# A change to a kernel

A Trainium2 kernel in raw Bass. Each change is traced through the code before it is run; then its result is given, and at the end why.

## The inputs

From the reference program:

~~~python
D_MODEL = 1024
BATCH = 1
SEQ = 256
DEPTH = 2
CHUNK = 64
Q_BLOCK = 128
EPS = 1e-6
FOX_HEAD_DIM = 64
FOX_WIDTH = D_MODEL // 4
FOX_HEADS = FOX_WIDTH // FOX_HEAD_DIM
HGRN_KEY_DIM = 128
HGRN_WIDTH = D_MODEL // 2
HGRN_HEADS = HGRN_WIDTH // 128
HGRN_VAL_DIM = HGRN_WIDTH // HGRN_HEADS
HGRN_FORGET_DIM = HGRN_HEADS * HGRN_KEY_DIM
S5_WIDTH = D_MODEL // 4
S5_GROUP = 16
S5_GROUPS = S5_WIDTH // S5_GROUP
S5_STATE = 64
MIX_WIDTH = FOX_WIDTH + HGRN_WIDTH + S5_WIDTH
D_FF = 2816
IN_SIZES = [FOX_WIDTH, FOX_WIDTH, FOX_WIDTH, FOX_HEADS,
            HGRN_FORGET_DIM, HGRN_FORGET_DIM, HGRN_WIDTH, HGRN_WIDTH,
            S5_WIDTH]
IN_WIDTH = sum(IN_SIZES)
IN_SPLITS = [int(v) for v in np.cumsum(IN_SIZES)[:-1]]
kernel_name = "hybrid_fox_hgrn2_s5_macaron"
~~~

The reference program's inputs, by name, type and shape:

~~~text
x: float32 [1, 256, 1024]
ffn1_norm: float32 [2, 1024]
ffn1_w_gate: float32 [2, 1024, 2816]
ffn1_w_up: float32 [2, 1024, 2816]
ffn1_w_down: float32 [2, 2816, 1024]
mix_norm: float32 [2, 1024]
w_in: float32 [2, 1024, 3076]
fox_f_bias: float32 [2, 4]
fox_q_gain: float32 [2, 64]
fox_k_gain: float32 [2, 64]
hgrn_lb: float32 [2, 512]
hgrn_o_gain: float32 [2, 512]
s5_lambda_re: float32 [2, 16, 64]
s5_lambda_im: float32 [2, 16, 64]
s5_log_step: float32 [2, 16]
s5_B_re: float32 [2, 16, 64, 16]
s5_B_im: float32 [2, 16, 64, 16]
s5_C_re: float32 [2, 16, 16, 64]
s5_C_im: float32 [2, 16, 16, 64]
s5_D: float32 [2, 256]
s5_glu_w: float32 [2, 256, 256]
s5_glu_b: float32 [2, 256]
w_out: float32 [2, 1024, 1024]
ffn2_norm: float32 [2, 1024]
ffn2_w_gate: float32 [2, 1024, 2816]
ffn2_w_up: float32 [2, 1024, 2816]
ffn2_w_down: float32 [2, 2816, 1024]
~~~

## The kernel

This version passes the check below. Parts that the changes do not touch are left out, as marked.

~~~python
from contextlib import ExitStack
import numpy as np
import concourse.bass as bass
from concourse import mybir
F32 = mybir.dt.float32
F32R = mybir.dt.float32r
U8 = mybir.dt.uint8
ALU = mybir.AluOpType
ACT = mybir.ActivationFunctionType
AX = mybir.AxisListType
P = 128
DEPTH = 2
T = 256
D = 1024
KT = D // P
FF = 2816
ITERS = FF // 256
FOX_HEADS, FOX_DIM = 4, 64
HEADS = 4
GROUPS, GROUP, STATE = 16, 16, 64
S5_TILES = GROUPS * STATE // P
CHUNK = 64
LAG = 4
NC = T // LAG
EPS = 1e-6
FFN_UNITS = 3 * ITERS
IN_UNITS = 12
OUT_UNITS = 4
UNITS = 2 * FFN_UNITS + IN_UNITS + OUT_UNITS
SPLIT_UNITS = 2 * FFN_UNITS
RING = 3
AHEAD = 2
VISITS = UNITS // RING
COLS = {}
_at = 0
for _name, _n in [("gain_mix", KT), ("gain_ffn2", KT), ("gain_next", KT), ("lam_re", S5_TILES),
                  ("lam_im", S5_TILES), ("log_step", S5_TILES), ("lb_logit", 2 * HEADS), ("later_layer", 1),
                  ("o_gain", HEADS), ("skip", 2), ("glu_b", 2), ("q_gain", 1), ("k_gain", 1), ("f_bias", 1),
                  ("w_forget", KT * FOX_HEADS), ("b_re", 2 * P), ("b_im", 2 * P),
                  ("c_re", S5_TILES * 32), ("c_im", S5_TILES * 32), ("glu_w", 512),
                  ("row_re", 2 * P), ("row_im", 2 * P), ("row_step", 2 * P), ("bt_re", S5_TILES * 32),
                  ("bt_im", S5_TILES * 32)]:
    COLS[_name] = (_at, _n)
    _at += _n
NPAR = _at
LEVELS = [1, 2, 4, 8, 16, 32, 64]
NLEV = len(LEVELS)
NSTEP = NLEV + 2
TWO_PI = 2.0 * np.pi
PI_A = 6.28125
PI_B = float(np.float32(np.round((TWO_PI - PI_A) * 2.0 ** 22) / 2.0 ** 22))
PI_C = float(np.float32(TWO_PI - PI_A - PI_B))
ROUND = 1.5 * 2.0 ** 23
SCALARS = [-2.0, 1.0, 0.0]
class Steps:
    def __init__(self, engine, sem, layer, per_layer):
        self.engine, self.sem, self.base, self.per_layer, self.n = engine, sem, layer * per_layer, per_layer, 0
    def mark(self, instruction):
        self.n += 1
        return instruction.then_inc(self.sem, 1)
    def wait(self):
        if self.n:
            self.engine.wait_ge(self.sem, self.base + self.n)
    def close(self):
        assert self.n == self.per_layer, f"{self.n} steps in a layer, not {self.per_layer}"
DVE_STEPS = 67
POOL_STEPS = 70
def build(nc, xT, stream, params, gain0, consts, masks, out):
    ctx = ExitStack()
    with ctx:
        def sb(name, shape, dt=F32, where=ctx):
            return where.enter_context(nc.sbuf_tensor(name, shape, dt))
        def sem(name):
            return ctx.enter_context(nc.semaphore(name))
# ... lines 75 to 80 left out
        rstd = sb("rstd", [P, T])
# ... lines 82 to 92 left out
        rows = sb("rows", [P, 8, 2 * P])
# ... lines 94 to 119 left out
        key = sb("key", [P, HEADS, T])
# ... lines 121 to 124 left out
        attn = sb("attn", [P, 2 * HEADS, P])
        attn_x = sb("attn_x", [P, HEADS, P])
        v_b = sb("v_b", [P, 2, 512])
        osq = orms[:, 0, :, :].rearrange("p h t -> p (h t)")
        orn = orms[:, 1, :, :].rearrange("p h t -> p (h t)")
        u = sb("u", [P, 2, T])
        s5a = rows[:, 0:4, :].rearrange("p a (j c) -> p (a j) c", j=4).rearrange("p (j a) c -> p j a c", a=2)
        s5b = rows[:, 4:8, :].rearrange("p a (j c) -> p (a j) c", j=4).rearrange("p (j a) c -> p j a c", a=2)
        xs = sb("xs", [P, S5_TILES, 2, NC + 1])
        y = trig_tmp[:, 0:4, :].rearrange("p (a b) t -> p a (b t)", a=2)
        z = trig_tmp[:, 4:8, :].rearrange("p (a b) t -> p a (b t)", a=2)
        bg = sb("bg", [P, HEADS, T])
        fqk = sb("fqk", [P, 2, 2, T])
        fsq = sb("fsq", [P, 2, 2 * T])
        fv = sb("fv", [P, 2, 256])
        fl = sb("fl", [4, 4, T])
        fox_out = fsq[:, 0, :].rearrange("p (a t) -> p a t", a=2)
        s5_out = cos[:, :, :].rearrange("p (m j) c -> p m (j c)", m=2)
        sc = sb("sc", [P, FOX_HEADS, 384])
        raw.append(rows[:, :, :].rearrange("p a t -> p (a t)"))
        pT = w_lag[:, :, :, :].rearrange("p a b c -> p (a b c)")
        fst = sb("fst", [P, 4, 8])
        ps = ctx.enter_context(nc.psum_tensor("ps", [P, 8 * 512], F32))
        def bank(b, n=1):
            return ps[:, b * 512:(b + n) * 512]
        def out_bank(n):
            return bank((n + 2) % 4)
        ident = con[:, 0:P]
        def head_row(hd, n):
            return ident[0:4, hd:hd + 1].broadcast_to([4, n])
        ones = con[:, P:2 * P]
        halves = con[:, 2 * P:3 * P]
        cmask = con[:, 3 * P:3 * P + 384]
        carry = con[:, 3 * P + 384:3 * P + 384 + T]
        def scalar(value, shape):
            at = 3 * P + 384 + T + SCALARS.index(value)
            col = con[:, at:at + 1]
            for _ in shape[2:]:
                col = col.unsqueeze(1)
            return col.broadcast_to(shape)
        def prm(name, a=0, n=None):
            at, size = COLS[name]
            return par[:, at + a:at + (size if n is None else a + n)]
        hgrn_out = ring[:, :, :, :].rearrange("p (h j) a c -> p h (j a c)", h=HEADS)
        raw_loaded = [sem(f"raw_loaded{s}") for s in range(4)]
# ... lines 170 to 231 left out
        af_ln = sem("af_ln")
        cum_ready = sem("cum_ready")
# ... lines 234 to 256 left out
            def load(n, slot):
                sp.dma_start(raw[slot][:, :], stream[bass.ds(n, 1), :, :].rearrange("o p c -> p (o c)")
                             ).then_inc(raw_loaded[slot], 16)
            def load_split(n, at, slot):
                sp.wait_ge(hi_written, n + 1)
                sp.wait_ge(lo_written, n + 1)
                load(at, slot)
# ... lines 264 to 297 left out
        def _(pool):
# ... lines 299 to 305 left out
            pool.dma_start(trig_tmp[:, 0:NLEV, :], masks).then_inc(consts_loaded, 16)
            def sum_squares(norm, first=False):
                for m in range(1, KT):
                    pool.wait_ge(sq_ready, norm * KT + m + 1)
                    if m == 1:
                        if not first:
                            pool.wait_ge(sums_done, norm)
                        a = sq[:, 0, :]
                    else:
                        pool.wait_ge(sumsq_added, norm * 7 + m - 1)
                        a = sumsq[:, :]
                    pool.tensor_tensor(sumsq[:, :], a, sq[:, m % 4, :], ALU.add).then_inc(sumsq_added, 1)
            sum_squares(0, first=True)
            with pool.Fori(0, DEPTH) as l:
# ... lines 320 to 324 left out
                def squared(r):
                    pc, psn = rot[:, r, 0, :], rot[:, r, 1, :]
                    qc, qs = rot[:, 1 - r, 0, :], rot[:, 1 - r, 1, :]
                    t1 = s5s[:, 11, :]
                    steps.wait()
                    steps.mark(pool.tensor_tensor(qc, pc, pc, ALU.mult))
                    pool.tensor_tensor(t1, psn, psn, ALU.mult)
                    steps.mark(pool.tensor_tensor(qs, pc, psn, ALU.mult))
                    steps.wait()
                    steps.mark(pool.tensor_tensor(qc, qc, t1, ALU.subtract))
                    steps.mark(pool.tensor_tensor(qs, qs, qs, ALU.add))
# ... lines 336 to 422 left out
        def _(e):
            def square(norm, m, first=False):
                if not first or m >= 4:
                    e.wait_ge(sumsq_added, norm * 7 + (m - 4 if m > 5 else 1 if m >= 4 else 0))
                e.activation(sq[:, m % 4, :], x[:, m, :], ACT.Square).then_inc(sq_ready, 1)
            def boundary(norm, hi_at, wait_x, gain):
                for m in range(KT):
                    wait_x(m)
                    if hi_at is None:
                        e.activation(h[:, m, :], x[:, m, :], ACT.Copy, scale=gain[:, m:m + 1]
                                     ).then_inc(h_ready, 1)
                    else:
                        e.activation(xg_hi[:, m, :], x[:, m, :], ACT.Copy, scale=gain[:, m:m + 1]
                                     ).then_inc(xg_hi_ready, 1)
                    square(norm, m)
            def split_hi(n, visit, slot):
                e.wait_ge(raw_loaded[slot], (visit + 1) * 16)
                e.wait_ge(units_done, n + 1)
                e.activation(hi[slot][:, :], raw[slot][:, :], ACT.Copy).then_inc(hi_written, 1)
            def ffn_start(n0, v0, norm, rstd_step):
                split_hi(n0 + 2, v0, 2)
                e.wait_ge(sums_done, norm + 1)
                e.activation(ln_ms[:, :], bank(7)[:, 0:T], ACT.Ln, scale=1.0 / D, bias=eps[:, :]
                             ).then_inc(rstd_steps, 1)
                e.wait_ge(rstd_steps, rstd_step)
                e.activation(rstd[:, :], ln_ms[:, :], ACT.Exp, scale=-0.5).then_inc(rstd_ready, 1)
                split_hi(n0 + 3, v0 + 1, 0)
            def ffn_steps(f, n0, v0, ahead, between=lambda: None, later=lambda: None):
                def gated(i, odd, after_silu=lambda: None, first=False):
                    e.wait_ge(gate_scaled, f * ITERS + i + 1)
                    e.activation(silu[:, :, :], gate[:, :, :], ACT.Silu).then_inc(silu_done, 1)
                    after_silu()
                    e.wait_ge(act_ready, f * ITERS + i + 1)
                    if not first:
                        e.wait_ge(units_done, n0 + i * 3 - 1 + RING)
                    e.activation(act_hi[odd][:, :, :], act[:, :, :], ACT.Copy).then_inc(act_hi_ready, 1)
                def split_three(i, first=False):
                    if not first:
                        split_hi(n0 + i * 3 + 5, v0 + i + 1, 2)
                    split_hi(n0 + i * 3 + 6, v0 + i + 2, 0)
                    split_hi(n0 + i * 3 + 7, v0 + i + 2, 1)
# ... lines 464 to 491 left out
            with e.Fori(0, DEPTH) as l:
# ... lines 493 to 496 left out
                def parameters():
                    e.wait_ge(par_loaded, l * 16 + 16)
                    e.activation(rows[:, 7, :], prm("row_step"), ACT.Exp)
                    e.activation(s5s[:, 0, :], prm("log_step"), ACT.Exp).then_inc(s5_dt, 1)
                    e.wait_ge(s5_args, l * 2 + 1)
                    e.activation(mag[:, :], s5s[:, 1, :], ACT.Exp).then_inc(s5_funs, 1)
                    e.activation(lbs[:, 2:4, :], lbs[:, 0:2, :], ACT.Exp).then_inc(s5_funs, 1)
                    e.wait_ge(s5_args, l * 2 + 2)
                    e.activation(s5s[:, 4, :], s5s[:, 3, :], ACT.Sin).then_inc(s5_funs, 1)
                    e.activation(s5s[:, 5, :], s5s[:, 3, :], ACT.Sin, scale=0.5).then_inc(s5_funs, 1)
                def row_functions():
                    e.wait_ge(row_args, l + 1)
                    e.activation(rows[:, 0, :], rows[:, 0, :], ACT.Exp).then_inc(row_funs, 1)
                    e.activation(rows[:, 2, :], rows[:, 1, :], ACT.Sin).then_inc(row_funs, 1)
                    e.activation(rows[:, 3, :], rows[:, 1, :], ACT.Sin, scale=0.5).then_inc(row_funs, 1)
                ffn_steps(l * 2, l * SPLIT_UNITS, l * VISITS, False, parameters, row_functions)
                def wait_x1(m):
                    e.wait_ge(x_ready, l * 24 + m + 1)
                boundary(l * 3 + 1, None, wait_x1, prm("gain_mix"))
                e.wait_ge(sums_done, l * 3 + 2)
                e.activation(ln_ms[:, :], bank(7)[:, 0:T], ACT.Ln, scale=1.0 / D, bias=eps[:, :]).then_inc(rstd_steps, 1)
                e.activation(rstd_tok[:, 2:4], bank(7)[:, T:T + 2], ACT.Ln, scale=1.0 / D, bias=eps[:, :]
                             ).then_inc(rstd_steps, 1)
# ... lines 520 to 522 left out
                e.activation(lag_out[:, :], bank(6)[:, 0:192], ACT.Copy).then_inc(lag_ready, 1)
                e.activation(rstd[:, :], ln_ms[:, :], ACT.Exp, scale=-0.5).then_inc(rstd_ready, 1)
                e.wait_ge(proj_dve, l * 9 + 3)
                e.activation(key[:, :, :], bf[:, :, :], ACT.Sigmoid).then_inc(bf_sig, 1)
                def values(n, dst):
                    e.wait_ge(rstd_ready, l * 3 + 2)
                    e.wait_ge(in_used, l * IN_UNITS + n + 1)
                    for t in range(2):
                        e.activation(dst(t), bank(4 + n % 2)[:, t * 256:(t + 1) * 256], ACT.Copy,
                                     scale=rstd_tok[:, t:t + 1]).then_inc(proj_act, 1)
                def fox_norm(w):
                    e.wait_ge(proj_dve, l * 9 + 6 + w)
                    e.activation(fsq[:, w, :], fqk[:, w, :, :].rearrange("p a t -> p (a t)"), ACT.Square
                                 ).then_inc(fsq_ready, 1)
                def fox_rms():
                    for w in range(2):
                        e.wait_ge(fsum_done, l * 2 + w + 1)
                        e.activation(fsq[:, w, :], bank(6 + w), ACT.Ln, scale=1.0 / FOX_DIM, bias=eps[:, :]
                                     ).then_inc(fln, 1)
                    for w in range(2):
                        e.wait_ge(fln, l * 2 + w + 1)
                        e.activation(fsq[:, w, :], fsq[:, w, :], ACT.Exp, scale=-0.5).then_inc(frn_ready, 1)
                def fox_exp(t):
                    e.wait_ge(max_ready, l * 2 + 2 - t)
                    for hd in range(FOX_HEADS):
                        part = sc[:, hd, 0:P] if t == 0 else sc[:, hd, P:384]
                        e.activation(part, part, ACT.Exp, bias=fst[:, 1, t * 4 + hd:t * 4 + hd + 1],
                                     accum_out=fst[:, 2, t * 4 + hd:t * 4 + hd + 1]).then_inc(exp_done, 1)
                pT_heads = pT.rearrange("p (h c) -> p h c", c=384)
                e.wait_ge(y_ready, l + 1)
                e.activation(z, y, ACT.Gelu_apprx_tanh).then_inc(z_ready, 1)
                e.wait_ge(glu_done, l + 1)
                for m in range(2):
                    last = e.activation(y[:, m, :], bank(7)[:, m * T:(m + 1) * T], ACT.Sigmoid,
                                        bias=prm("glu_b", m, 1))
                last.then_inc(sg_ready, 1)
                fox_norm(0)
                fox_norm(1)
                e.wait_ge(af_abs, l + 1)
                e.activation(fl[:, 1, :], fl[:, 1, :], ACT.Exp, scale=-1.0).then_inc(af_exp, 1)
                e.wait_ge(af_exp, l + 1)
                e.activation(fl[:, 1, :], fl[:, 1, :], ACT.Ln, bias=ones[0:4, 0:1]).then_inc(af_ln, 1)
                values(7, lambda t: v_b[:, t, 0:256])
                fox_rms()
                values(8, lambda t: v_b[:, t, 256:512])
                fox_exp(1)
                values(9, lambda t: fv[:, t, :])
                fox_exp(0)
                e.wait_ge(pt_done, l * 2 + 1)
                e.activation(pT_heads[:, 0:2, P:384], bank(6).rearrange("p (h c) -> p h c", c=T), ACT.Copy
                             ).then_inc(pt_act, 1)
                e.wait_ge(o_done, l + 1)
                e.activation(osq[:, :], bank(0, 2), ACT.Square).then_inc(osq_ready, 1)
                e.wait_ge(pt_done, l * 2 + 2)
                e.activation(pT_heads[:, :, 0:P], bank(6).rearrange("p (h c) -> p h c", c=P), ACT.Copy
                             ).then_inc(pt_act, 1)
                e.wait_ge(osum_done, l + 1)
                e.activation(orn[:, :], bank(2, 2), ACT.Ln, scale=1.0 / P, bias=eps[:, :]).then_inc(oln, 1)
                e.wait_ge(oln, l + 1)
                e.activation(osq[:, :], orn[:, :], ACT.Exp, scale=-0.5).then_inc(orn_ready, 1)
# ... lines 583 to 588 left out
                def wait_x2(m):
                    e.wait_ge(x_ready, l * 24 + 8 + m + 1)
                boundary(l * 3 + 2, l * 2 + 1, wait_x2, prm("gain_ffn2"))
                ffn_start(l * SPLIT_UNITS + FFN_UNITS, l * VISITS + 16, l * 3 + 2, l * 4 + 4)
                ffn_steps(l * 2 + 1, l * SPLIT_UNITS + FFN_UNITS, l * VISITS + 16, True)
                def wait_x3(m):
                    e.wait_ge(x_ready, l * 24 + 16 + m + 1)
                boundary(l * 3 + 3, l * 2 + 2, wait_x3, prm("gain_next"))
        @block.tensor
        def _(pe):
            def three(acc, w_hi, w_lo, a_hi, a_lo, start, stop):
                pe.matmul(acc, w_hi, a_hi, start=start, stop=False, skip_group_check=True)
                pe.matmul(acc, w_hi, a_lo, start=False, stop=False, skip_group_check=True)
                return pe.matmul(acc, w_lo, a_hi, start=False, stop=stop, skip_group_check=True)
            def down_acc(m):
                return bank(m // 2)[:, (m % 2) * T:(m % 2 + 1) * T]
            def row_sums(norm, tokens):
                pe.wait_ge(consts_loaded, 32)
                pe.wait_ge(sumsq_added, norm * 7 + 7)
                last = pe.matmul(bank(7)[:, 0:T], ones, sumsq[:, :], start=True, stop=True)
                if tokens:
                    for t in range(2):
                        last = pe.matmul(bank(7)[:, T + t:T + t + 1], sumsq[:, t * P:(t + 1) * P], ones[:, 0:1],
                                         start=True, stop=True, skip_group_check=True)
                last.then_inc(sums_done, 1)
# ... lines 614 to 629 left out
                def gate_up(half, n, slot, b, first):
                    pe.wait_ge(lo_written, n + 1 + RING)
                    for m in range(2):
                        for k in range(KT):
                            w = k * 256 + m * P
                            last = three(bank(b + m)[:, half * T:(half + 1) * T], hi[slot][:, w:w + P],
                                         lo[slot][:, w:w + P], xg_hi[:, k, :], xg_lo[:, k, :],
                                         k == 0, k == KT - 1)
                    last.then_inc(units_done, 1)
# ... lines 639 to 667 left out
            with pe.Fori(0, DEPTH) as l:
                ffn(l * 2, l * SPLIT_UNITS, l * 3)
                dve_units = [0, 1, 2, 3, 4, 5, 6, 10, 11]
                def unit_loaded(n):
                    pe.wait_ge(raw_loaded[n % RING], (l * VISITS + ITERS + n // RING + 1) * 16)
                def unit_ready(n):
                    if n - 2 in dve_units:
                        pe.wait_ge(proj_dve, l * 9 + dve_units.index(n - 2) + 1)
                    elif n >= 2:
                        pe.wait_ge(proj_act, l * 6 + (n - 2 - 7) * 2 + 2)
                def project(n, at_tile={}):
                    unit_ready(n)
                    unit_loaded(n)
                    b = bank(4 + n % 2)
                    for k in range(KT):
                        if k in at_tile:
                            at_tile[k]()
                        if n == 0:
                            pe.wait_ge(h_ready, l * KT + k + 1)
                        for m in range(2):
                            last = pe.matmul(b[:, m * T:(m + 1) * T],
                                             raw[n % RING][:, k * 256 + m * P:k * 256 + m * P + P], h[:, k, :],
                                             start=k == 0 and m == 0, stop=k == KT - 1, skip_group_check=True)
                    last.then_inc(in_used, 1)
                def project_tokens(n, at_tile={}):
                    unit_ready(n)
                    unit_loaded(n)
                    b = bank(4 + n % 2)
                    for k in range(KT):
                        if k in at_tile:
                            at_tile[k]()
                        for t in range(2):
                            last = pe.matmul(b[:, t * 256:(t + 1) * 256], h[:, k, t * P:(t + 1) * P],
                                             raw[n % RING][:, k * 256:(k + 1) * 256],
                                             start=k == 0 and t == 0, stop=k == KT - 1, skip_group_check=True)
                    last.then_inc(in_used, 1)
# ... lines 704 to 719 left out
                def lag_matrix():
                    pe.wait_ge(tables_ready, l * 2 + 2)
                    for h in range(2):
                        for part, name in enumerate(("bt_re", "bt_im")):
                            for q in range(4):
                                jj = q * 2 + h
                                last = pe.matmul(bank(6)[32 * q:32 * q + 32, h * 96:(h + 1) * 96],
                                                 prm(name, jj * 32, 32), c_out[:, part, jj, 0:3, :],
                                                 start=h == 0 and part == 0, stop=part == 1, skip_group_check=True)
                    last.then_inc(lag_done, 1)
                def level(n):
                    b = bank(2 * (n % 2), 2)
                    pe.wait_ge(kq_ready, l * (NSTEP - 1) + max(n, 1))
                    if n == 0:
                        pe.wait_ge(bu_read, l + 1)
                    if n >= 2:
                        pe.wait_ge(lev_read, l * NSTEP + n - 1)
                    for hd in range(HEADS):
                        if n == NSTEP - 1:
                            last = pe.matmul(b[:, hd * P:(hd + 1) * P], key[:, hd, 0:P], qd[:, hd, P:T],
                                             start=True, stop=True, skip_group_check=True)
                            continue
                        for t in range(2):
                            i = hd * 2 + t
                            tok = slice(t * P, (t + 1) * P)
                            if n == 0:
                                last = pe.matmul(b[:, i * P:(i + 1) * P], key[:, hd, tok], bq[:, hd, tok],
                                                 start=True, stop=True, skip_group_check=True)
                            else:
                                c = qd[:, hd, tok].rearrange("p (n s k) -> p n s k", s=2, k=LEVELS[n - 1])
                                last = pe.matmul(b[:, i * P // 2:(i + 1) * P // 2], key[:, hd, tok], c[:, :, 1, :],
                                                 start=True, stop=True, skip_group_check=True)
                    last.then_inc(lev_done, 1)
                def fox_sums(w):
                    pe.wait_ge(fsq_ready, l * 2 + w + 1)
                    if w == 0:
                        pe.wait_ge(y_ready, l + 1)
                    pe.matmul(bank(6 + w), halves, fsq[:, w, :], start=True, stop=True).then_inc(fsum_done, 1)
# ... lines 758 to 778 left out
                def s5_glu():
                    pe.wait_ge(z_ready, l + 1)
                    for m in range(2):
                        for k in range(2):
                            last = pe.matmul(bank(7)[:, m * T:(m + 1) * T], prm("glu_w", k * T + m * P, P),
                                             z[:, k, :], start=k == 0, stop=k == 1, skip_group_check=True)
                    last.then_inc(glu_done, 1)
                def fox_scores(t, first):
                    n, tok = (t + 1) * P, slice(t * P, (t + 1) * P)
                    dst = lambda hd: bank(6 + hd % 2)[:, hd // 2 * n:(hd // 2 + 1) * n]
                    def products(pair):
                        if pair == 0 and t == 1:
                            pe.wait_ge(fqk_ready, l * 2 + 2)
                            pe.wait_ge(cum_ready, l + 1)
                            pe.wait_ge(frn_ready, l * 2 + 2)
                        elif pair == 0:
                            pe.wait_ge(sc_read, l * 2 + 1)
                        for hd in (2 * pair, 2 * pair + 1):
                            r = 64 * (hd % 2)
                            pe.matmul(dst(hd), fqk[r:r + 64, 0, pair, tok], fqk[r:r + 64, 1, pair, 0:n],
                                      start=True, stop=False, skip_group_check=True)
                    def sums(hd):
                        pe.matmul(dst(hd), fl[:, 2, tok], head_row(hd, n), start=False, stop=False,
                                  skip_group_check=True)
                        last = pe.matmul(dst(hd), head_row(hd, P), fl[:, 3, 0:n], start=False, stop=True,
                                         skip_group_check=True)
                        if hd == FOX_HEADS - 1:
                            last.then_inc(sc_done, 1)
                    steps = [lambda: products(0), lambda: sums(0), lambda: sums(1), lambda: products(1),
                             lambda: sums(2), lambda: sums(3)]
                    return {first + i: step for i, step in enumerate(steps)}
                def fox_transposes(t):
                    if t == 1:
                        pe.wait_ge(p_ready, l * 2 + 1)
                        pe.wait_ge(sc_read, l * 2 + 2)
                    else:
                        pe.wait_ge(p_ready, l * 2 + 2)
                        pe.wait_ge(pt_act, l * 2 + 1)
                    i = 0
                    for hd in range(FOX_HEADS):
                        for part in ((1, 2) if t == 1 else (0,)):
                            last = pe.transpose(ps[:, 6 * 512 + i * P:6 * 512 + (i + 1) * P],
                                                sc[:, hd, part * P:(part + 1) * P], ident)
                            i += 1
                    last.then_inc(pt_done, 1)
# ... lines 824 to 838 left out
                def hgrn_output():
                    pe.wait_ge(lev_read, l * NSTEP + NSTEP)
                    pe.wait_ge(proj_act, l * 6 + 4)
                    for hd in range(HEADS):
# ... lines 843 to 847 left out
                        pe.matmul(o[:, at + P:at + T], v_b[:, 0, w], attn_x[:, hd, :], start=True, stop=False,
                                  skip_group_check=True)
                        last = pe.matmul(o[:, at + P:at + T], v_b[:, 1, w], attn[:, hd * 2 + 1, :], start=False,
                                         stop=True, skip_group_check=True)
                    last.then_inc(o_done, 1)
                def hgrn_sums():
                    pe.wait_ge(osq_ready, l + 1)
                    for b in range(2):
                        last = pe.matmul(bank(2 + b), ones, osq[:, b * 512:(b + 1) * 512], start=True, stop=True)
                    last.then_inc(osum_done, 1)
                lag_matrix()
                project(0)
                row_sums(l * 3 + 1, True)
                project(1)
                project(2, {0: s5_input})
                project(3)
                project(4)
                project(5, {2: s5_output})
                project(6, {1: lambda: level(0), 3: lambda: level(1), 5: s5_glu})
                pe.wait_ge(sg_ready, l + 1)
                for k in range(KT):
                    last = pe.matmul(bank(7)[0:4, 0:T], prm("w_forget", k * 4, 4), h[:, k, :], start=k == 0,
                                     stop=k == KT - 1)
                last.then_inc(af_done, 1)
                pe.wait_ge(af_abs, l + 1)
                project_tokens(7, {2: lambda: level(2), 5: lambda: level(3)})
                project_tokens(8, {1: lambda: level(4), 3: lambda: fox_sums(0), 4: lambda: fox_sums(1),
                                   6: lambda: level(5)})
                project_tokens(9, {1: lambda: level(6), **fox_scores(1, 2)})
                level(7)
                project(10, {1: lambda: level(8), **fox_scores(0, 2)})
                fox_transposes(1)
                hgrn_output()
                project(11, {2: lambda: fox_transposes(0), 3: hgrn_sums, 6: fox_output})
                def project_out(n, tiles, last_part):
                    for k in tiles:
                        if k < 2:
# ... lines 885 to 911 left out
        def _(v):
            def acc(m):
                return bank(m // 2)[:, (m % 2) * T:(m % 2 + 1) * T]
            def split_lo(n, slot):
                v.wait_ge(hi_written, n + 1 + RING)
                v.tensor_tensor(lo[slot][:, :], raw[slot][:, :], hi[slot][:, :].bitcast(F32), ALU.subtract
                                ).then_inc(lo_written, 1)
            def rest_of_x(f, m, gain):
                if f is None:
                    return
                v.wait_ge(xg_hi_ready, f * KT + m + 1)
                v.scalar_tensor_tensor(xg_lo[:, m, :], x[:, m, :], gain[:, m:m + 1], xg_hi[:, m, :].bitcast(F32),
                                       ALU.mult, ALU.subtract).then_inc(xg_lo_ready, 1)
            def boundary(wait_acc, scale, f, gain, acc=acc):
                for m in range(KT):
                    wait_acc(m)
                    v.scalar_tensor_tensor(x[:, m, :], acc(m), scale, x[:, m, :], ALU.mult, ALU.add
                                           ).then_inc(x_ready, 1)
                    if m >= 1:
                        rest_of_x(f, m - 1, gain)
                rest_of_x(f, KT - 1, gain)
# ... lines 933 to 946 left out
            def ffn_steps(f, n0, norm, ahead, between=lambda: None):
                def split_three(i, first=False):
                    if not first:
                        split_lo(n0 + i * 3 + 5, 2)
                    split_lo(n0 + i * 3 + 6, 0)
                    split_lo(n0 + i * 3 + 7, 1)
# ... lines 953 to 978 left out
            with v.Fori(0, DEPTH) as l:
# ... lines 980 to 1059 left out
                def wait_ffn1(m):
                    if m < KT - 2:
                        v.wait_ge(acc_done, l * 6 + m // 2 + 1)
                    else:
                        v.wait_ge(units_done, l * SPLIT_UNITS + FFN_UNITS + RING)
                boundary(wait_ffn1, 0.5, None, prm("gain_mix"))
                wide = rstd[:, :].unsqueeze(1).broadcast_to([P, 2, T])
                def take_lags():
                    v.wait_ge(in_used, l * IN_UNITS + 1)
                    r = rstd[:, :].rearrange("p (c i) -> p i c", i=LAG)
                    for m in range(2):
                        last = v.tensor_tensor(u[:, m, :].rearrange("p (i c) -> p i c", i=LAG),
                                               bank(4)[:, m * T:(m + 1) * T].rearrange("p (c i) -> p i c", i=LAG), r,
                                               ALU.mult)
                    last.then_inc(proj_dve, 1)
                def take(n, dst):
                    v.wait_ge(in_used, l * IN_UNITS + n + 1)
                    v.tensor_tensor(dst, bank(4 + n % 2).rearrange("p (m t) -> p m t", m=2), wide, ALU.mult
                                    ).then_inc(proj_dve, 1)
                def s5_scan():
# ... lines 1080 to 1099 left out
                    v.tensor_tensor(xs[:, :, 0, 1:], s5a[:, :, 0, :], s5b[:, :, 1, :], ALU.subtract)
                    v.tensor_tensor(xs[:, :, 1, 1:], s5a[:, :, 1, :], s5b[:, :, 0, :], ALU.add).then_inc(xs_ready, 1)
                def extend(n):
                    v.wait_ge(lev_done, l * NSTEP + n + 1)
                    size, f = LEVELS[n - 1], span[n - 1]
                    if n == NLEV:
                        v.tensor_tensor(qd[:, :, T - size:], qd[:, :, T - size:],
                                        f[:, :, 2:3].broadcast_to([P, HEADS, size]), ALU.mult)
                        v.tensor_tensor(key[:, :, 0:size], key[:, :, 0:size],
                                        f[:, :, 1:2].broadcast_to([P, HEADS, size]), ALU.mult).then_inc(kq_ready, 1)
                        return
                    blocks = [P, HEADS * T // (2 * size), size]
                    pair = f[:, :, :].rearrange("p h (n s) -> p (h n) s", s=2)
                    q = qd[:, :, :].rearrange("p h (n s k) -> p (h n) s k", s=2, k=size)[:, :, 1, :]
                    k = key[:, :, :].rearrange("p h (n s k) -> p (h n) s k", s=2, k=size)[:, :, 0, :]
                    v.tensor_tensor(q, q, pair[:, :, 0:1].broadcast_to(blocks), ALU.mult)
                    v.tensor_tensor(k, k, pair[:, :, 1:2].broadcast_to(blocks), ALU.mult).then_inc(kq_ready, 1)
                def scores(n):
                    v.wait_ge(lev_done, l * NSTEP + n + 1)
                    b = bank(2 * (n % 2), 2)
                    if n == 0:
                        v.tensor_tensor(attn[:, :, :], b.rearrange("p (i t) -> p i t", t=P),
                                        ident.unsqueeze(1).broadcast_to([P, 2 * HEADS, P]), ALU.mult
                                        ).then_inc(lev_read, 1)
                        return
                    if n == NSTEP - 1:
                        v.tensor_copy(attn_x[:, :, :].rearrange("p h t -> p (h t)"), b[:, 0:HEADS * P]
                                      ).then_inc(lev_read, 1)
                        return
                    v.wait_ge(lev_read, l * NSTEP + n)
                    v.memset(tick[:, :], 0.0)
                    size = LEVELS[n - 1]
                    m = mask[:, (n - 1) * P:n * P].rearrange("p (n s k) -> p n s k", s=2, k=size)[:, :, 1, :]
                    v.copy_predicated(attn[:, :, :].rearrange("p i (n s k) -> p i n s k", s=2, k=size)[:, :, :, 1, :],
                                      m.unsqueeze(1).broadcast_to([P, 2 * HEADS, P // (2 * size), size]),
                                      b[:, 0:512].rearrange("p (i n k) -> p i n k", i=2 * HEADS, k=size)
                                      ).then_inc(lev_read, 1)
# ... lines 1137 to 1158 left out
                for m in range(2):
                    last = v.scalar_tensor_tensor(y[:, m, :], u[:, m, :], prm("skip", m, 1),
                                                  bank(6)[:, m * T:(m + 1) * T], ALU.mult, ALU.add)
                last.then_inc(y_ready, 1)
                take(5, fqk[:, 0, :, :])
                scores(0)
                extend(1)
                scores(1)
                take(6, fqk[:, 1, :, :])
                v.wait_ge(sg_ready, l + 1)
                by_lag = lambda t: t.rearrange("p m (i c) -> p m i c", i=LAG)
                for m in range(2):
                    last = v.tensor_tensor(s5_out[:, m, :].rearrange("p (c i) -> p i c", i=LAG), by_lag(z)[:, m, :, :],
                                           by_lag(y)[:, m, :, :], ALU.mult)
                last.then_inc(mix_s5, 1)
                v.wait_ge(af_done, l + 1)
                st.mark(v.tensor_tensor(fl[:, 0, :], bank(7)[0:4, 0:T], rstd[0:4, :], ALU.mult))
                st.wait()
                st.mark(v.tensor_scalar(fl[:, 0, :], fl[:, 0, :], prm("f_bias")[0:4, :], None, ALU.add))
                st.wait()
                st.mark(v.tensor_scalar(fl[:, 1, :], fl[:, 0, :], -1.0, None, ALU.mult))
                st.wait()
                v.tensor_tensor(fl[:, 1, :], fl[:, 1, :], fl[:, 0, :], ALU.max).then_inc(af_abs, 1)
                extend(2)
                scores(2)
                v.wait_ge(af_ln, l + 1)
                st.mark(v.tensor_scalar(fl[:, 0, :], fl[:, 0, :], 0.0, None, ALU.min))
                st.wait()
                st.mark(v.tensor_tensor(fl[:, 0, :], fl[:, 0, :], fl[:, 1, :], ALU.subtract))
                st.wait()
                st.mark(v.tensor_tensor_scan(fl[:, 2, :], ones[0:4, 0:1].broadcast_to([4, T]), fl[:, 0, :], 0.0,
                                             ALU.mult, ALU.add))
                st.wait()
                v.tensor_scalar(fl[:, 3, :], fl[:, 2, :], -1.0, None, ALU.mult).then_inc(cum_ready, 1)
                extend(3)
                scores(3)
                extend(4)
                scores(4)
                st.mark(v.tensor_scalar(fst[:, 0, 0:1], prm("q_gain"), FOX_DIM ** -0.5, None, ALU.mult))
                st.wait()
                for w in range(2):
                    v.wait_ge(frn_ready, l * 2 + w + 1)
                    t = fqk[:, w, :, :].rearrange("p a t -> p (a t)")
                    v.scalar_tensor_tensor(t, t, fst[:, 0, 0:1] if w == 0 else prm("k_gain"), fsq[:, w, :],
                                           ALU.mult, ALU.mult).then_inc(fqk_ready, 1)
                def fox_mask(t):
                    v.wait_ge(sc_done, l * 2 + 2 - t)
                    at, n = t * P, (t + 1) * P
                    for odd in range(2):
                        last = v.tensor_tensor(sc[:, odd:4:2, at:at + n],
                                               bank(6 + odd)[:, 0:2 * n].rearrange("p (h s) -> p h s", h=2),
                                               cmask[:, at:at + n].unsqueeze(1).broadcast_to([P, 2, n]), ALU.add)
                    last.then_inc(sc_read, 1)
                    v.wait_ge(sc_read, l * 2 + 2 - t)
# ... lines 1213 to 1216 left out
                def fox_probabilities(t):
                    v.wait_ge(exp_done, l * 8 + 8 - 4 * t)
                    at, n = t * P, (t + 1) * P
                    st.mark(v.reciprocal(fst[:, 3, t * 4:t * 4 + 4], fst[:, 2, t * 4:t * 4 + 4]))
                    st.wait()
                    v.tensor_tensor(sc[:, :, at:at + n], sc[:, :, at:at + n],
                                    fst[:, 3, t * 4:t * 4 + 4].unsqueeze(2).broadcast_to([P, 4, n]), ALU.mult
                                    ).then_inc(p_ready, 1)
# ... lines 1225 to 1251 left out
                def wait_out(m):
                    if m % 2 == 0:
                        v.wait_ge(out_unit_done, l * OUT_UNITS + m // 2 + 1)
                boundary(wait_out, 1.0, l * 2 + 1, prm("gain_ffn2"),
                         lambda m: out_bank(m // 2)[:, (m % 2) * T:(m % 2 + 1) * T])
                ffn_steps(l * 2 + 1, l * SPLIT_UNITS + FFN_UNITS, l * 3 + 2, True)
                def wait_ffn2(m):
                    if m < KT - 2:
                        v.wait_ge(acc_done, l * 6 + 3 + m // 2 + 1)
                    else:
                        v.wait_ge(units_done, l * SPLIT_UNITS + 2 * FFN_UNITS + RING)
                boundary(wait_ffn2, 0.5, l * 2 + 2, prm("gain_next"))
def _tiles(w, cols):
    k = w.shape[0] // P
    return w.reshape(k, P, cols // 256, 256).transpose(2, 1, 0, 3).reshape(cols // 256, P, k * 256)
def _unit_stream(inputs, l):
    def ffn(name):
        g = _tiles(inputs[name + "_w_gate"][l], FF)
        u = _tiles(inputs[name + "_w_up"][l], FF)
        d = inputs[name + "_w_down"][l].reshape(ITERS, 2, P, D).transpose(0, 2, 1, 3).reshape(ITERS, P, 2 * D)
        order = [g[0], u[0]]
        for i in range(1, ITERS):
            order += [g[i], u[i], d[i - 1]]
        return order + [d[ITERS - 1]]
# ... lines 1276 to 1282 left out
    w_in = list(_tiles(cols, IN_UNITS * 256))
    w_out = list(_tiles(inputs["w_out"][l], D))
    return ffn("ffn1") + w_in + w_out + ffn("ffn2")
def _params(inputs, l):
    par = np.zeros((P, NPAR), np.float32)
    def put(name, a):
        at, n = COLS[name]
        par[:a.shape[0], at:at + n] = a
    def cols(v):
        return v.reshape(-1, P).T
    place = [4 * (n % 2) + n // 2 for n in range(S5_TILES)]
    def states(v):
        return cols(v)[:, place]
    def by_row(v):
        return np.repeat(v.reshape(2, 4, 1, P), 32, axis=2).reshape(2, P, P).transpose(1, 0, 2).reshape(P, 2 * P)
    put("gain_mix", cols(inputs["mix_norm"][l]))
    put("gain_ffn2", cols(inputs["ffn2_norm"][l]))
    put("gain_next", cols(inputs["ffn1_norm"][(l + 1) % DEPTH]))
    put("lam_re", states(inputs["s5_lambda_re"][l].reshape(-1)))
    put("lam_im", states(inputs["s5_lambda_im"][l].reshape(-1)))
    put("log_step", states(np.repeat(inputs["s5_log_step"][l], STATE)))
    put("row_re", by_row(inputs["s5_lambda_re"][l].reshape(-1)))
    put("row_im", by_row(inputs["s5_lambda_im"][l].reshape(-1)))
    put("row_step", by_row(np.repeat(inputs["s5_log_step"][l], STATE)))
    put("lb_logit", np.concatenate([cols(inputs["hgrn_lb"][d]) for d in range(DEPTH)], axis=1))
    put("later_layer", np.full((P, 1), 1.0 if l else 0.0, np.float32))
    put("o_gain", cols(inputs["hgrn_o_gain"][l]))
    put("skip", cols(inputs["s5_D"][l]))
    put("glu_b", cols(inputs["s5_glu_b"][l]))
    put("q_gain", np.tile(inputs["fox_q_gain"][l], 2)[:, None])
    put("k_gain", np.tile(inputs["fox_k_gain"][l], 2)[:, None])
    put("f_bias", inputs["fox_f_bias"][l][:, None])
    forget = inputs["w_in"][l][:, 3 * 256:3 * 256 + FOX_HEADS]
    put("w_forget", forget.reshape(KT, P, FOX_HEADS).transpose(1, 0, 2).reshape(P, -1))
    put("glu_w", inputs["s5_glu_w"][l].reshape(2, P, 256).transpose(1, 0, 2).reshape(P, -1))
    for name, src in (("b_re", "s5_B_re"), ("b_im", "s5_B_im")):
        w = inputs[src][l]
        a = np.zeros((P, 2, P), np.float32)
        for g in range(GROUPS):
            r, c = (g * GROUP) % P, (g % 2) * STATE
            a[r:r + GROUP, g // 8, c:c + STATE] = w[g].T
        put(name, a.reshape(P, -1))
    for name, src, turn in (("c_re", "s5_C_re", 1), ("c_im", "s5_C_im", 1), ("bt_re", "s5_B_re", 0),
                            ("bt_im", "s5_B_im", 0)):
        w = inputs[src][l]
        a = np.zeros((P, S5_TILES, 32), np.float32)
        for g in range(GROUPS):
            r, c = (g % 2) * STATE, (g % 2) * GROUP
            a[r:r + STATE, g // 2, c:c + GROUP] = w[g].T if turn else w[g]
        put(name, a[:, place, :].reshape(P, -1))
    return par
def _constants():
    i = np.arange(P)
    causal = np.where(i[:, None] >= i[None, :], 0.0, -1e30)
    carry = np.tile((np.arange(T) % CHUNK != 0).astype(np.float32), (P, 1))
    con = np.concatenate([np.eye(P), np.ones((P, P)), (i[:, None] // 64 == i[None, :] // 64),
                          causal, np.zeros((P, P)), causal, carry,
                          np.tile(np.array(SCALARS), (P, 1))], axis=1).astype(np.float32)
    masks = []
    for size in LEVELS:
        masks.append((i[:, None] // (2 * size) == i[None, :] // (2 * size))
                     & (i[:, None] % (2 * size) < size) & (i[None, :] % (2 * size) >= size))
    return con, np.stack(masks, axis=1).astype(np.float32)
def kernel(**inputs):
    import concourse.bacc as bacc
    from concourse.bass_utils import run_bass_kernel_spmd
    inputs = {k: np.asarray(v) for k, v in inputs.items()}
# ... lines 1350 to 1359 left out
    args = {n: nc.dram_tensor(n, a.shape, mybir.dt.from_np(a.dtype), kind="ExternalInput").ap()
            for n, a in arrays.items()}
    out = nc.dram_tensor("out", (P, KT, T), F32, kind="ExternalOutput").ap()
# ... lines 1363 to 1366 left out
~~~

## The check

Each version is built for the chip and then run in the instruction-level simulator with its race detector on. The run must end, and the outputs must be finite and agree with the reference within bounds. A version can fail by a data race, a semaphore race, a deadlock, NaN or inf, wrong values, a read of memory that it has not written, or a refusal by the build. The simulator fills memory that was never written with NaN and refuses most reads of bytes that still belong to an earlier tile. The race detector takes semaphore waits and drains, with what follows from them, as order. Queue order serves between TensorE's matmuls and transposes, except in the row-tile case below; on another engine it does not order a compute instruction's write after an earlier compute instruction's read, whatever the distance. It also counts as data races, when nothing orders them, two engines on one PSUM bank and 32-partition quadrant, reads included; two matmuls from different row tiles of one tiling mode into one bank and quadrant; and two Pool instructions in which different Q7 cores both read or both write the same 16 partitions, the cores being counted from each operand's start partition. A wait on an engine's compute instruction covers its earlier compute instructions. Most reads of SBUF or PSUM bytes last written under another tensor's name are refused, padding included.

## Change 1, to the kernel above

~~~diff
--- before.py
+++ after.py
@@ -22,6 +22,7 @@
 CHUNK = 64
 LAG = 4
 NC = T // LAG
+GATES = 32 + FOX_HEADS
 EPS = 1e-6
 FFN_UNITS = 3 * ITERS
 IN_UNITS = 12
@@ -36,7 +37,7 @@
 for _name, _n in [("gain_mix", KT), ("gain_ffn2", KT), ("gain_next", KT), ("lam_re", S5_TILES),
                   ("lam_im", S5_TILES), ("log_step", S5_TILES), ("lb_logit", 2 * HEADS), ("later_layer", 1),
                   ("o_gain", HEADS), ("skip", 2), ("glu_b", 2), ("q_gain", 1), ("k_gain", 1), ("f_bias", 1),
-                  ("w_forget", KT * FOX_HEADS), ("b_re", 2 * P), ("b_im", 2 * P),
+                  ("w_forget", KT * GATES), ("query_rows", 2), ("key_rows", 2 * FOX_HEADS), ("b_re", 2 * P), ("b_im", 2 * P),
                   ("c_re", S5_TILES * 32), ("c_im", S5_TILES * 32), ("glu_w", 512),
                   ("row_re", 2 * P), ("row_im", 2 * P), ("row_step", 2 * P), ("bt_re", S5_TILES * 32),
                   ("bt_im", S5_TILES * 32)]:
@@ -46,6 +47,7 @@
 LEVELS = [1, 2, 4, 8, 16, 32, 64]
 NLEV = len(LEVELS)
 NSTEP = NLEV + 2
+KEY_ROWS = (4, 5, 0, 1)
 TWO_PI = 2.0 * np.pi
 PI_A = 6.28125
 PI_B = float(np.float32(np.round((TWO_PI - PI_A) * 2.0 ** 22) / 2.0 ** 22))
@@ -137,7 +139,7 @@
         fqk = sb("fqk", [P, 2, 2, T])
         fsq = sb("fsq", [P, 2, 2 * T])
         fv = sb("fv", [P, 2, 256])
-        fl = sb("fl", [4, 4, T])
+        fl = sb("fl", [GATES, 6, T])
         fox_out = fsq[:, 0, :].rearrange("p (a t) -> p a t", a=2)
         s5_out = cos[:, :, :].rearrange("p (m j) c -> p m (j c)", m=2)
         sc = sb("sc", [P, FOX_HEADS, 384])
@@ -150,8 +152,6 @@
         def out_bank(n):
             return bank((n + 2) % 4)
         ident = con[:, 0:P]
-        def head_row(hd, n):
-            return ident[0:4, hd:hd + 1].broadcast_to([4, n])
         ones = con[:, P:2 * P]
         halves = con[:, 2 * P:3 * P]
         cmask = con[:, 3 * P:3 * P + 384]
@@ -561,7 +561,7 @@
                 e.wait_ge(af_abs, l + 1)
                 e.activation(fl[:, 1, :], fl[:, 1, :], ACT.Exp, scale=-1.0).then_inc(af_exp, 1)
                 e.wait_ge(af_exp, l + 1)
-                e.activation(fl[:, 1, :], fl[:, 1, :], ACT.Ln, bias=ones[0:4, 0:1]).then_inc(af_ln, 1)
+                e.activation(fl[:, 1, :], fl[:, 1, :], ACT.Ln, bias=ones[0:GATES, 0:1]).then_inc(af_ln, 1)
                 values(7, lambda t: v_b[:, t, 0:256])
                 fox_rms()
                 values(8, lambda t: v_b[:, t, 256:512])
@@ -798,9 +798,7 @@
                             pe.matmul(dst(hd), fqk[r:r + 64, 0, pair, tok], fqk[r:r + 64, 1, pair, 0:n],
                                       start=True, stop=False, skip_group_check=True)
                     def sums(hd):
-                        pe.matmul(dst(hd), fl[:, 2, tok], head_row(hd, n), start=False, stop=False,
-                                  skip_group_check=True)
-                        last = pe.matmul(dst(hd), head_row(hd, P), fl[:, 3, 0:n], start=False, stop=True,
+                        last = pe.matmul(dst(hd), fl[:, 3, tok], fl[:, KEY_ROWS[hd], 0:n], start=False, stop=True,
                                          skip_group_check=True)
                         if hd == FOX_HEADS - 1:
                             last.then_inc(sc_done, 1)
@@ -866,7 +864,7 @@
                 project(6, {1: lambda: level(0), 3: lambda: level(1), 5: s5_glu})
                 pe.wait_ge(sg_ready, l + 1)
                 for k in range(KT):
-                    last = pe.matmul(bank(7)[0:4, 0:T], prm("w_forget", k * 4, 4), h[:, k, :], start=k == 0,
+                    last = pe.matmul(bank(7)[0:GATES, 0:T], prm("w_forget", k * GATES, GATES), h[:, k, :], start=k == 0,
                                      stop=k == KT - 1)
                 last.then_inc(af_done, 1)
                 pe.wait_ge(af_abs, l + 1)
@@ -1172,9 +1170,9 @@
                                            by_lag(y)[:, m, :, :], ALU.mult)
                 last.then_inc(mix_s5, 1)
                 v.wait_ge(af_done, l + 1)
-                st.mark(v.tensor_tensor(fl[:, 0, :], bank(7)[0:4, 0:T], rstd[0:4, :], ALU.mult))
+                st.mark(v.tensor_tensor(fl[:, 0, :], bank(7)[0:GATES, 0:T], rstd[0:GATES, :], ALU.mult))
                 st.wait()
-                st.mark(v.tensor_scalar(fl[:, 0, :], fl[:, 0, :], prm("f_bias")[0:4, :], None, ALU.add))
+                st.mark(v.tensor_scalar(fl[:, 0, :], fl[:, 0, :], prm("f_bias")[0:GATES, :], None, ALU.add))
                 st.wait()
                 st.mark(v.tensor_scalar(fl[:, 1, :], fl[:, 0, :], -1.0, None, ALU.mult))
                 st.wait()
@@ -1186,10 +1184,16 @@
                 st.wait()
                 st.mark(v.tensor_tensor(fl[:, 0, :], fl[:, 0, :], fl[:, 1, :], ALU.subtract))
                 st.wait()
-                st.mark(v.tensor_tensor_scan(fl[:, 2, :], ones[0:4, 0:1].broadcast_to([4, T]), fl[:, 0, :], 0.0,
+                st.mark(v.tensor_tensor_scan(fl[:, 2, :], ones[0:GATES, 0:1].broadcast_to([GATES, T]), fl[:, 0, :], 0.0,
                                              ALU.mult, ALU.add))
                 st.wait()
-                v.tensor_scalar(fl[:, 3, :], fl[:, 2, :], -1.0, None, ALU.mult).then_inc(cum_ready, 1)
+                cum = fl[:, 2, :]
+                v.tensor_scalar(fl[:, 3, :], cum, prm("query_rows", 0, 1)[0:GATES, :], prm("query_rows", 1, 1)[0:GATES, :],
+                                ALU.mult, ALU.add)
+                for hd in range(FOX_HEADS):
+                    last = v.tensor_scalar(fl[:, KEY_ROWS[hd], :], cum, prm("key_rows", 2 * hd, 1)[0:GATES, :],
+                                           prm("key_rows", 2 * hd + 1, 1)[0:GATES, :], ALU.mult, ALU.add)
+                last.then_inc(cum_ready, 1)
                 extend(3)
                 scores(3)
                 extend(4)
@@ -1311,9 +1315,18 @@
     put("glu_b", cols(inputs["s5_glu_b"][l]))
     put("q_gain", np.tile(inputs["fox_q_gain"][l], 2)[:, None])
     put("k_gain", np.tile(inputs["fox_k_gain"][l], 2)[:, None])
-    put("f_bias", inputs["fox_f_bias"][l][:, None])
-    forget = inputs["w_in"][l][:, 3 * 256:3 * 256 + FOX_HEADS]
-    put("w_forget", forget.reshape(KT, P, FOX_HEADS).transpose(1, 0, 2).reshape(P, -1))
+    rows = np.r_[0:FOX_HEADS, 32:32 + FOX_HEADS]
+    bias, query, key = np.zeros((GATES, 1)), np.zeros((GATES, 2)), np.zeros((GATES, FOX_HEADS, 2))
+    bias[rows, 0] = np.tile(inputs["fox_f_bias"][l], 2)
+    query[0:FOX_HEADS, 0] = query[32:, 1] = 1.0
+    for hd in range(FOX_HEADS):
+        key[32 + hd, hd, 0], key[hd, hd, 1] = -1.0, 1.0
+    put("f_bias", bias)
+    put("query_rows", query)
+    put("key_rows", key.reshape(GATES, -1))
+    forget = np.zeros((D, GATES), np.float32)
+    forget[:, rows] = np.tile(inputs["w_in"][l][:, 3 * 256:3 * 256 + FOX_HEADS], 2)
+    put("w_forget", forget.reshape(KT, P, GATES).transpose(1, 0, 2).reshape(P, -1))
     put("glu_w", inputs["s5_glu_w"][l].reshape(2, P, 256).transpose(1, 0, 2).reshape(P, -1))
     for name, src in (("b_re", "s5_B_re"), ("b_im", "s5_B_im")):
         w = inputs[src][l]
~~~

### Trace

1. The diff in order.
 - `GATES = 36` is added.
 - `w_forget` grows to 8*36 = 288 columns; `query_rows` (2) and `key_rows` (8) are new columns of `par`.
 - `KEY_ROWS = (4, 5, 0, 1)` selects planes of `fl`.
 - `fl` goes from [4, 4, T] to [36, 6, T]; `head_row` goes.
 - ACT's Ln bias is `ones[0:36]`.
 - `sums(hd)` becomes one matmul, K = 36, into bank 6 + hd%2.
 - The forget projection writes bank 7, partitions 0:36.
 - The DVE gate ops widen to 36 partitions.
 - The negation is replaced by five `tensor_scalar` writes, to planes 3, 4, 5, 0, 1; `cum_ready` moves to the last.
 - `_params` fills the new columns.

2. Host data. `rows` = 0..3, 32..35. `bias[rows, 0]` takes 8 values from a tiled 4-vector. `forget[:, rows]` takes [1024, 8]. The reshape to (8, 128, 36), transposed, puts k-tile k at columns k*36..k*36+35, which matches `prm("w_forget", k * GATES, GATES)`; k = 7 reads 252..287, the last of 288. `key.reshape(36, -1)` puts (hd, s) at column 2*hd + s, matching `2 * hd` and `2 * hd + 1`; hd = 3 uses 6 and 7 of 8. For `f_bias`, `query_rows` and `key_rows`, rows above 35 stay zero and are never read. The indices agree.

3. Values on the unused rows 4..31. Weights and bias are zero, so f = 0, |f| = 0, Exp gives 1, Ln(1 + 1) = 0.693, min(0, 0) - 0.693 = -0.693, and the scan ends near -177. These are finite, so multiplying by 0 gives 0 and no NaN can arise.

4. Algebra of the score term. Plane 3: rows 0..3 are cum*1 + 0, rows 32..35 are cum*0 + 1, the rest 0. Key plane for hd: row 32+hd is -cum_hd, row hd is 1, the rest 0. For hd = 0 the contraction gives cum_0[q]*1 + 1*(-cum_0[k]); for hd = 3, rows 3 and 35 give the same form with plane 1. The old pair of matmuls added cum[q] through `fl[:, 2]` and -cum[k] through `fl[:, 3]`. Same sum. `stop=True` sits on the sole remaining matmul, and `start=False` adds onto the `products` output.

5. Do the five new writes run into earlier accesses? Plane 0 was last written by the subtract and last read by the scan; the scan is marked and `st.wait()` precedes the group. Plane 1 was read by the subtract, also marked and waited for, and written by ACT's Ln, which `v.wait_ge(af_ln, l + 1)` orders. Plane 2 is only read. The five outputs are distinct planes and none feeds another. `prm` scalars are two F32 [36, 1] operands in SBUF from partition 0; the Trainium skill asks that two pointer scalars share a dtype, and they do. The number of `st.mark` calls is unchanged, so `DVE_STEPS` still fits.

6. Does one `cum_ready` cover planes 3, 4, 5 and 0? It rides on the hd = 3 write, and the check says that a wait on an engine's compute instruction covers its earlier compute instructions. It rises once per layer, so `pe.wait_ge(cum_ready, l + 1)` meets 1 then 2. `fox_scores(1, ...)` waits for it before its products; `fox_scores(0, ...)` comes later on PE. Nothing printed rewrites `fl` between them.

7. Next layer. PE reads planes 0, 1, 3, 4, 5 in layer 0 up to `sums(3)` in `project(10)`. DVE's first `fl` write in layer 1 follows `v.wait_ge(af_done, 2)`, set by a later PE matmul. The Trainium skill states that matmuls complete in program order, so those reads are over. Planes 4 and 5 are written later still.

8. Bank 7, partitions 0:36. The output now touches quadrant 1 as well as 0. The earlier user is `s5_glu`, read by ACT's Sigmoid on all partitions; `pe.wait_ge(sg_ready, l + 1)` holds the projection. DVE reads bank 7 after `af_done`, and `pe.wait_ge(af_abs, l + 1)` precedes PE's next work, including `fox_sums(1)` into bank 7. `af_abs` follows that DVE read. Each zero region is cleared at k = 0 only, with one group open. No collision.

9. Row tiles. `products` uses `fqk[r:r + 64, ...]` with r = 0 for even heads (bank 6) and r = 64 for odd heads (bank 7). The old `sums` contracted 4 rows, a 32-row tile. With K = 36 it needs a 64-row tile at row 0, now the same mode as `products`. Question: for hd = 1, does row tile 0 meet row tile 64 in bank 7, quadrants 0 to 3?

10. The issue order for t = 1, first = 2 decides it. At k = 2 `products(0)` goes out: hd 0 tile 0 into bank 6, hd 1 tile 64 into bank 7. Then `project_tokens(9)` issues its two k = 2 matmuls, K = 128. At k = 3 comes `sums(0)`, then two more K = 128. At k = 4 comes `sums(1)`, then two K = 128. At k = 5 `products(1)`, two K = 128; k = 6 `sums(2)`; k = 7 `sums(3)`, two K = 128, then `level(7)`. So every switch between tile 64 and tile 0 on bank 7 has full-height matmuls between, which occupy both tiles, in another tiling mode. For t = 0 inside `project(10)` the keys are again 2..7 and each k issues two K = 128 matmuls. Adjacent pairs in 64-row mode are only the two inside `products`, in different banks. The full-height matmuls order what lies on either side, if the detector chains through them as its queue-order rule suggests; this is the least certain link.

11. Zero regions across heads: `products(1)` with `start=True` clears bank 6 and 7 bits, but `sums(0)` and `sums(1)` have closed their groups by then. The reduction from two matmuls to one leaves this order.

12. First writers. Planes 0 to 5 of `fl` are each written on 36 partitions before PE reads them. Plane 1 is written by DVE before ACT's Exp, through `af_abs`. `ones[0:36, 0:1]` comes from constants already loaded. All operands start at partition 0.

13. Space: `fl` grows by 2048 bytes per partition and `par` by 266 columns, 1064 bytes. The total cannot be formed with allocations left out. No printed line still calls `head_row`.

14. Weighing: the arithmetic, the waits and the reuse of planes 0 and 1 close. The riskiest new access is `sums(1)`, a row-0 tile of the 64-row mode writing bank 7 after the row-64 product; the K = 128 projection matmuls of each k between the steps close it. A smaller risk is the 3 KiB of growth. The forecast is a pass.

Verdict before the run: it passes the check (chance of passing: 80 in 100).

### Result

The version failed with a data race.

~~~text
PsumBankConflict: PSUM bank conflict (core 0): PE WRITE(ps) and the earlier PE WRITE(ps) both use PSUM bank 7, partitions 0-31, and nothing orders them: the earlier instruction is PE instruction #1980 and engine PE is only synchronized with PE instructions through #1962. PSUM collision: two Tensor Engine matmuls from different row tiles (stationary operands at SBUF partitions 64 and 0, tiling mode 64x128) write the same PSUM bank quadrant (partitions 0-127 and 0-127) without ordering. The PE array runs different row tiles of one tiling mode concurrently; on trn2 this is NRT error 1004 (PSUM_COLLISION) at 4 or more fp32 columns per matmul and silently wrong sums at 1-2 columns.
Prior Instruction I-2782 :  PE Matmult out=[dt.float32@ps_set+3584:[[4096, 128], [1, 256]]] in=[dt.float32@fqk_set+66048:[[1024, 64], [1, 256]], dt.float32@fqk_set+65664:[[1024, 64], [1, 128]]] start_tensor_calc=True stop_tensor_calc=False tile_size=(64, 128) tile_position=(64, 0) 
Current Instruction I-2788 :  PE Matmult out=[dt.float32@ps_set+3584:[[4096, 128], [1, 256]]] in=[dt.float32@fl_set+1280:[[1536, 36], [1, 256]], dt.float32@fl_set+896:[[1536, 36], [1, 128]]] start_tensor_calc=False stop_tensor_calc=True tile_size=(64, 128) tile_position=(0, 0) 
~~~

## Trying a fix

Step 9 asks the right question; step 10's answer fails. The prior write, I-2782, is #1980: `products(0)` for hd = 1, 64 rows of `fqk` from partition 64. I-2788 is `sums(1)`: 36 rows of `fl`, planes 3 and 5, from partition 0. Both are tile size (64, 128) and write all four quadrants of bank 7. PE is synchronized only through #1962, so the K = 128 matmuls between them give no order. `GATES = 32 + FOX_HEADS` set this off: four rows took a 32-row tile, 36 take a 64-row one. hd = 3, and both odd heads at t = 0, repeat it. A repair must take the one-matmul `sums` out of 64-row mode. Eight contiguous rows carry both halves in the old 32-row mode, without waits or padding.

~~~diff
--- before.py
+++ after.py
@@ -23,5 +23,5 @@
 LAG = 4
 NC = T // LAG
-GATES = 32 + FOX_HEADS
+GATES = 2 * FOX_HEADS
 EPS = 1e-6
 FFN_UNITS = 3 * ITERS
@@ -1316,10 +1316,10 @@
     put("q_gain", np.tile(inputs["fox_q_gain"][l], 2)[:, None])
     put("k_gain", np.tile(inputs["fox_k_gain"][l], 2)[:, None])
-    rows = np.r_[0:FOX_HEADS, 32:32 + FOX_HEADS]
+    rows = np.r_[0:GATES]
     bias, query, key = np.zeros((GATES, 1)), np.zeros((GATES, 2)), np.zeros((GATES, FOX_HEADS, 2))
     bias[rows, 0] = np.tile(inputs["fox_f_bias"][l], 2)
-    query[0:FOX_HEADS, 0] = query[32:, 1] = 1.0
+    query[0:FOX_HEADS, 0] = query[FOX_HEADS:, 1] = 1.0
     for hd in range(FOX_HEADS):
-        key[32 + hd, hd, 0], key[hd, hd, 1] = -1.0, 1.0
+        key[FOX_HEADS + hd, hd, 0], key[hd, hd, 1] = -1.0, 1.0
     put("f_bias", bias)
     put("query_rows", query)
~~~

With K = 8, `sums` returns to the 32-row tile at row 0 that the passing kernel used beside the 64-row products. Rows 0..3 and 4..7 still give cum[q] - cum[k]. Every operand starts at partition 0, and the forget output stays in quadrant 0. `w_forget` shrinks to 64 columns, so space only falls; step counts stay. What remains is a fault the first one hid, in the rewritten planes of `fl` or in left-out lines; steps 5 to 7 speak against the former. Chance of passing: 93 in 100.

The patched version passed the check.

The pass confirms that, with eight contiguous rows, no pair is flagged at either t; it was not run on a chip. The 32-row tile for K = 8 is inferred. The patch cures the fault, keeps the single-matmul `sums`, and gives up only the second half's start at row 32. "Every operand starts at partition 0" holds for the gate operands; odd-head `products` start at 64 through `fqk[r:r + 64, ...]`. The four changed lines, in two hunks, were tested together. The try's "A repair must take the one-matmul `sums` out of 64-row mode" is too strict: by the check's rule, a semaphore wait or drain that orders each such pair would also serve.

## Why change 1 failed

The rule is the check's own: two matmuls from different row tiles of one tiling mode may not use one bank and quadrant without order, and queue order does not serve across row tiles. In the passing kernel the products at rows 0 and 64 wrote separate banks, and the gate matmuls contracted 4 rows, likely in a 32-row mode.

The message and the Trainium skill's PSUM page both give the rule and the chip's error 1004. Whether these matmuls, with full-height ones between, would overlap on a chip was not run.

The trace in hindsight. Step 10 went wrong. Step 9 had asked about the exact hazard. Step 10 then closed it with "The full-height matmuls order what lies on either side, if the detector chains through them as its queue-order rule suggests". The stated rule says otherwise: queue order serves between TensorE's matmuls and transposes, "except in the row-tile case below", and it names no intervening matmul that restores it. Only semaphore waits and drains, with what follows from them, were left, and `sums` has no wait at all. The step called this "the least certain link", yet step 14 used it as the closing line and forecast a pass.

The t = 0 schedule, which step 10 also closed, likely had the same fault, since its `products` and `sums` use the same tiles and banks; the failing run stopped at its first report, and the patched version moved both schedules at once. The step's issue order agrees with the gap between the two instruction ids. The byte counts in step 13 hold.

To carry over. When a change alters the contraction height or the start partition of a matmul that writes a bank and quadrant which another partial-height matmul also writes, work out the tile size and row position of both. If they are different row tiles of one mode, look for a semaphore wait or a drain that orders them, and do not count other matmuls in the queue as order.
